# Expert down-projection: weight rows stored consecutively per partition, with the hidden units reordered to match through the up product, lane multiply, transposes and `m_hT` counts

A Trainium2 kernel in raw Bass, reviewed for correctness before it was run.

## The reference

~~~python
import math
import jax, jax.numpy as jnp
from jax import lax
import numpy as np
D_MODEL = 1024
BATCH = 1
SEQ = 256
DEPTH = 2
CHUNK = 64
N_A_LAYERS = DEPTH // 2
N_B_LAYERS = DEPTH - N_A_LAYERS
N_DENSE_LAYERS = (DEPTH + 1) // 2
N_MOE_LAYERS = DEPTH // 2
A_HEADS = 8
A_HEAD_DIM = D_MODEL // A_HEADS
A_WIDTH = A_HEADS * A_HEAD_DIM
A_CONV = 4
A_IN_COLS = 4 * A_WIDTH + 2 * A_HEADS
B_Q_HEADS = 16
B_KV_HEADS = 4
B_HEAD_DIM = 64
B_GROUP = B_Q_HEADS // B_KV_HEADS
WINDOW = 128
WINDOW_CHUNKS = WINDOW // CHUNK
BAND = (WINDOW_CHUNKS + 1) * CHUNK
REL_BUCKETS = 32
REL_MAX_DIST = 128
D_FF = 2816
N_EXPERTS = 8
TOP_K = 2
D_FF_EXPERT = 3584
MOE_BLOCK = 256
EPS = 1e-6
kernel_name = "hybrid_yoco_deltanet_swa_sink_moe"
def rms_norm(x, w):
    xf = x.astype(jnp.float32)
    y = xf * lax.rsqrt(jnp.mean(xf * xf, axis=-1, keepdims=True) + EPS)
    return (y * w.astype(jnp.float32)).astype(x.dtype)
def l2_norm(x):
    xf = x.astype(jnp.float32)
    return xf * lax.rsqrt(jnp.sum(xf * xf, axis=-1, keepdims=True) + EPS)
def causal_depthwise_conv(x, w):
    c = x.shape[-1]
    return lax.conv_general_dilated(
        x, w.astype(x.dtype)[:, None, :], window_strides=(1,),
        padding=((A_CONV - 1, 0),), dimension_numbers=("NWC", "WIO", "NWC"),
        feature_group_count=c)
def gated_delta_rule_chunked(q, k, v, beta, g):
    bsz, L, H, dk = q.shape
    dv = v.shape[-1]
    n = L // CHUNK
    f32 = jnp.float32
    def to_chunks(t):
        return t.astype(f32).reshape(bsz, n, CHUNK, H, -1).transpose(1, 0, 3, 2, 4)
    q, k, v = to_chunks(q), to_chunks(k), to_chunks(v)
    beta = beta.astype(f32).reshape(bsz, n, CHUNK, H).transpose(1, 0, 3, 2)
    g = jnp.cumsum(g.astype(f32).reshape(bsz, n, CHUNK, H).transpose(1, 0, 3, 2), axis=-1)
    tri = jnp.tril(jnp.ones((CHUNK, CHUNK), bool))
    strict = jnp.tril(jnp.ones((CHUNK, CHUNK), bool), -1)
    decay = jnp.exp(jnp.where(tri, g[..., :, None] - g[..., None, :], -jnp.inf))
    k_beta = k * beta[..., None]
    lower = jnp.where(strict, jnp.einsum('nbhid,nbhjd->nbhij', k_beta, k) * decay, 0.0)
    eye = jnp.eye(CHUNK, dtype=f32)
    t_mat = lax.linalg.triangular_solve(eye + lower, jnp.broadcast_to(eye, lower.shape),
                                        left_side=True, lower=True, unit_diagonal=True)
    u = jnp.einsum('nbhij,nbhjd->nbhid', t_mat, v * beta[..., None])
    w = jnp.einsum('nbhij,nbhjd->nbhid', t_mat, k_beta * jnp.exp(g)[..., None])
    attn = jnp.einsum('nbhid,nbhjd->nbhij', q, k) * decay
    g_last = g[..., -1]
    q_dec = q * jnp.exp(g)[..., None]
    k_dec = k * jnp.exp(g_last[..., None] - g)[..., None]
    def step(state, inp):
        qd, kd, u_c, w_c, a_c, gl = inp
        v_new = u_c - jnp.einsum('bhcd,bhde->bhce', w_c, state)
        o_c = jnp.einsum('bhcd,bhde->bhce', qd, state) + jnp.einsum('bhij,bhje->bhie', a_c, v_new)
        state = state * jnp.exp(gl)[..., None, None] + jnp.einsum('bhcd,bhce->bhde', kd, v_new)
        return state, o_c
    s0 = jnp.zeros((bsz, H, dk, dv), f32)
    _, o = lax.scan(step, s0, (q_dec, k_dec, u, w, attn, g_last))
    return o.transpose(1, 0, 3, 2, 4).reshape(bsz, L, H, dv)
def gated_deltanet(hn, w_in, conv_w, a_log, dt_bias, onorm_w, w_out):
    bsz, L, _ = hn.shape
    proj = hn @ w_in
    qkv = jax.nn.silu(causal_depthwise_conv(proj[..., :3 * A_WIDTH], conv_w))
    gate = proj[..., 3 * A_WIDTH:4 * A_WIDTH]
    b_logit = proj[..., 4 * A_WIDTH:4 * A_WIDTH + A_HEADS]
    a_logit = proj[..., 4 * A_WIDTH + A_HEADS:]
    shp = (bsz, L, A_HEADS, A_HEAD_DIM)
    q = l2_norm(qkv[..., :A_WIDTH].reshape(shp)) * (A_HEAD_DIM ** -0.5)
    k = l2_norm(qkv[..., A_WIDTH:2 * A_WIDTH].reshape(shp))
    v = qkv[..., 2 * A_WIDTH:].reshape(shp)
    beta = jax.nn.sigmoid(b_logit.astype(jnp.float32))
    g = -jnp.exp(a_log.astype(jnp.float32)) * jax.nn.softplus(
        a_logit.astype(jnp.float32) + dt_bias.astype(jnp.float32))
    o = gated_delta_rule_chunked(q, k, v, beta, g).astype(hn.dtype)
    o = rms_norm(o, onorm_w) * jax.nn.silu(gate.reshape(shp))
    return o.reshape(bsz, L, A_WIDTH) @ w_out
def shared_kv_band(h, kv_norm_w, w_kv):
    bsz, L, _ = h.shape
    n = L // CHUNK
    kv = rms_norm(h, kv_norm_w) @ w_kv
    half = B_KV_HEADS * B_HEAD_DIM
    def band(t):
        t = t.reshape(bsz, n, CHUNK, B_KV_HEADS, B_HEAD_DIM)
        tp = jnp.pad(t, ((0, 0), (WINDOW_CHUNKS, 0), (0, 0), (0, 0), (0, 0)))
        return jnp.concatenate([tp[:, i:i + n] for i in range(WINDOW_CHUNKS + 1)], axis=2)
    return band(kv[..., :half]), band(kv[..., half:])
def t5_buckets(rel):
    nb = REL_BUCKETS // 2
    max_exact = nb // 2
    ret = jnp.where(rel > 0, nb, 0)
    dist = jnp.abs(rel)
    dist_f = jnp.maximum(dist, 1).astype(jnp.float32)
    large = max_exact + (jnp.log(dist_f / max_exact) / math.log(REL_MAX_DIST / max_exact)
                         * (nb - max_exact)).astype(jnp.int32)
    large = jnp.minimum(large, nb - 1)
    return ret + jnp.where(dist < max_exact, dist, large)
def swa_sink_attention(hn, w_q, sinks, w_o, k_band, v_band, bias):
    bsz, L, _ = hn.shape
    n = L // CHUNK
    q = (hn @ w_q).reshape(bsz, n, CHUNK, B_KV_HEADS, B_GROUP, B_HEAD_DIM) * (B_HEAD_DIM ** -0.5)
    s = jnp.einsum('bnqhgd,bnkhd->bnhgqk', q, k_band).astype(jnp.float32) + bias
    key_chunk = jnp.arange(n)[:, None] - WINDOW_CHUNKS + jnp.arange(BAND)[None, :] // CHUNK
    valid = (key_chunk >= 0)[None, :, None, None, None, :]
    s = jnp.where(valid, s, -jnp.inf)
    sink = sinks.astype(jnp.float32).reshape(B_KV_HEADS, B_GROUP)[:, :, None, None]
    m = jnp.maximum(jnp.max(s, axis=-1, keepdims=True), sink)
    p = jnp.exp(s - m)
    p = p / (jnp.sum(p, axis=-1, keepdims=True) + jnp.exp(sink - m))
    o = jnp.einsum('bnhgqk,bnkhd->bnqhgd', p.astype(v_band.dtype), v_band)
    return o.reshape(bsz, L, B_Q_HEADS * B_HEAD_DIM) @ w_o
def swiglu(hn, w_gate, w_up, w_down):
    return (jax.nn.silu(hn @ w_gate) * (hn @ w_up)) @ w_down
def moe_swiglu(hn, router_w, w_gate, w_up, w_down):
    bsz, L, d = hn.shape
    t = bsz * L
    a = t * TOP_K
    xt = hn.reshape(t, d)
    logits = (xt @ router_w).astype(jnp.float32)
    top_logit, top_idx = lax.top_k(logits, TOP_K)
    gate = jax.nn.softmax(top_logit, axis=-1)
    e_flat = top_idx.reshape(-1)
    tok_flat = jnp.arange(a, dtype=jnp.int32) // TOP_K
    w_flat = gate.reshape(-1)
    order = jnp.argsort(e_flat)
    se = e_flat[order]
    counts = jnp.bincount(e_flat, length=N_EXPERTS)
    g_start = jnp.cumsum(counts) - counts
    p_counts = (counts + MOE_BLOCK - 1) // MOE_BLOCK * MOE_BLOCK
    p_end = jnp.cumsum(p_counts)
    p_start = p_end - p_counts
    dest = p_start[se] + jnp.arange(a) - g_start[se]
    n_blocks = -(-a // MOE_BLOCK) + N_EXPERTS
    n_slots = n_blocks * MOE_BLOCK
    slot_tok = jnp.full((n_slots,), t, jnp.int32).at[dest].set(tok_flat[order])
    slot_w = jnp.zeros((n_slots,), jnp.float32).at[dest].set(w_flat[order])
    blk_e = jnp.minimum(jnp.searchsorted(p_end, jnp.arange(n_blocks) * MOE_BLOCK, side='right'),
                        N_EXPERTS - 1)
    x_pad = jnp.concatenate([xt, jnp.zeros((1, d), xt.dtype)], axis=0)
    xb = x_pad[slot_tok].reshape(n_blocks, MOE_BLOCK, d)
    def expert_block(args):
        xblk, e = args
        return (jax.nn.silu(xblk @ w_gate[e]) * (xblk @ w_up[e])) @ w_down[e]
    yb = lax.map(expert_block, (xb, blk_e)).reshape(n_slots, d)
    out = jnp.zeros((t + 1, d), jnp.float32).at[slot_tok].add(yb.astype(jnp.float32) * slot_w[:, None])
    return out[:t].astype(hn.dtype).reshape(bsz, L, d)
def setup_inputs(seed: int = 0) -> dict:
    key = jax.random.key(seed)
    ks = iter(jax.random.split(key, 32))
    f32 = jnp.float32
    def nrm(shape, scale):
        return jax.random.normal(next(ks), shape, f32) * scale
    def gain(shape):
        return 1.0 + nrm(shape, 0.02)
    dt = jnp.exp(jax.random.uniform(next(ks), (N_A_LAYERS, A_HEADS), f32,
                                    math.log(1e-3), math.log(1e-1)))
    return {
        "x": nrm((BATCH, SEQ, D_MODEL), 1.0),
        "attn_norm_w": gain((DEPTH, D_MODEL)),
        "ffn_norm_w": gain((DEPTH, D_MODEL)),
        "a_w_in": nrm((N_A_LAYERS, D_MODEL, A_IN_COLS), D_MODEL ** -0.5),
        "a_conv_w": nrm((N_A_LAYERS, A_CONV, 3 * A_WIDTH), A_CONV ** -0.5),
        "a_a_log": jnp.log(jax.random.uniform(next(ks), (N_A_LAYERS, A_HEADS), f32, 1.0, 16.0)),
        "a_dt_bias": dt + jnp.log(-jnp.expm1(-dt)),
        "a_onorm_w": gain((N_A_LAYERS, A_HEAD_DIM)),
        "a_w_out": nrm((N_A_LAYERS, A_WIDTH, D_MODEL), A_WIDTH ** -0.5),
        "kv_norm_w": gain((D_MODEL,)),
        "w_kv": nrm((D_MODEL, 2 * B_KV_HEADS * B_HEAD_DIM), D_MODEL ** -0.5),
        "b_w_q": nrm((N_B_LAYERS, D_MODEL, B_Q_HEADS * B_HEAD_DIM), D_MODEL ** -0.5),
        "b_sinks": nrm((N_B_LAYERS, B_Q_HEADS), 0.5),
        "b_w_o": nrm((N_B_LAYERS, B_Q_HEADS * B_HEAD_DIM, D_MODEL), (B_Q_HEADS * B_HEAD_DIM) ** -0.5),
        "rel_bias": nrm((REL_BUCKETS, B_Q_HEADS), 0.5),
        "ffn_w_gate": nrm((N_DENSE_LAYERS, D_MODEL, D_FF), D_MODEL ** -0.5),
        "ffn_w_up": nrm((N_DENSE_LAYERS, D_MODEL, D_FF), D_MODEL ** -0.5),
        "ffn_w_down": nrm((N_DENSE_LAYERS, D_FF, D_MODEL), D_FF ** -0.5),
        "moe_router": nrm((N_MOE_LAYERS, D_MODEL, N_EXPERTS), D_MODEL ** -0.5),
        "moe_w_gate": nrm((N_MOE_LAYERS, N_EXPERTS, D_MODEL, D_FF_EXPERT), D_MODEL ** -0.5),
        "moe_w_up": nrm((N_MOE_LAYERS, N_EXPERTS, D_MODEL, D_FF_EXPERT), D_MODEL ** -0.5),
        "moe_w_down": nrm((N_MOE_LAYERS, N_EXPERTS, D_FF_EXPERT, D_MODEL), D_FF_EXPERT ** -0.5),
        "final_norm_w": gain((D_MODEL,)),
    }
def reference(x, attn_norm_w, ffn_norm_w, a_w_in, a_conv_w, a_a_log, a_dt_bias, a_onorm_w,
              a_w_out, kv_norm_w, w_kv, b_w_q, b_sinks, b_w_o, rel_bias, ffn_w_gate, ffn_w_up,
              ffn_w_down, moe_router, moe_w_gate, moe_w_up, moe_w_down, final_norm_w):
    rel = (jnp.arange(BAND)[None, :] - WINDOW_CHUNKS * CHUNK) - jnp.arange(CHUNK)[:, None]
    bias = rel_bias[t5_buckets(rel)].astype(jnp.float32)
    bias = bias.transpose(2, 0, 1).reshape(B_KV_HEADS, B_GROUP, CHUNK, BAND)
    h = x
    k_band = v_band = None
    for i in range(DEPTH):
        hn = rms_norm(h, attn_norm_w[i])
        if i < N_A_LAYERS:
            h = h + gated_deltanet(hn, a_w_in[i], a_conv_w[i], a_a_log[i], a_dt_bias[i],
                                   a_onorm_w[i], a_w_out[i])
        else:
            j = i - N_A_LAYERS
            h = h + swa_sink_attention(hn, b_w_q[j], b_sinks[j], b_w_o[j], k_band, v_band, bias)
        hn = rms_norm(h, ffn_norm_w[i])
        if i % 2 == 0:
            h = h + swiglu(hn, ffn_w_gate[i // 2], ffn_w_up[i // 2], ffn_w_down[i // 2])
        else:
            h = h + moe_swiglu(hn, moe_router[i // 2], moe_w_gate[i // 2], moe_w_up[i // 2],
                               moe_w_down[i // 2])
        if i == N_A_LAYERS - 1:
            k_band, v_band = shared_kv_band(h, kv_norm_w, w_kv)
    return rms_norm(h, final_norm_w)
_drawn_inputs = setup_inputs
def setup_inputs(seed=0):
    import zlib
    import numpy as np
    out = dict(_drawn_inputs(seed))
    spreads = {}
    factors = {'kv_norm_w': 4.477, 'b_sinks': 40.213, 'final_norm_w': 7.971}
    for name, (base, spread) in spreads.items():
        noise = np.random.default_rng([zlib.crc32(name.encode()), seed]).standard_normal(out[name].shape)
        drawn = base * np.exp(spread * noise) if base else spread * noise
        out[name] = __import__('jax').numpy.asarray(drawn.astype(out[name].dtype))
    for name, factor in factors.items():
        out[name] = (out[name] * factor).astype(out[name].dtype)
    return out
~~~

## The kernel before

This version passed the check below.

Parts that the change does not touch are left out, as marked.

~~~python
import math
from contextlib import ExitStack
import numpy as np
import concourse.bass as bass
from concourse import mybir
F32 = mybir.dt.float32
F32R = mybir.dt.float32r
I32 = mybir.dt.int32
U32 = mybir.dt.uint32
ALU = mybir.AluOpType
ACT = mybir.ActivationFunctionType
AX = mybir.AxisListType
P = 128
T, D = 256, 1024
NT, KT = T // P, D // P
C = 64
NC = T // C
H, DH = 8, 128
JP = H // 2
NU = NT * H
CONV = 4
QH, KVH, HD = 16, 4, 64
PAIRS = QH // 2
BAND = 3 * C
BUCKETS, MAX_DIST = 32, 128
RELS = BAND + C - 1
FF, FS = 2816, 256
E, TOPK = 8, 2
FE, ES = 3584, 512
NF, NE = FF // FS, FE // ES
COLS = [2, 3, 0, 1, 4, 5, 6, 7]
LANE = 32
BLOCK = 3 * LANE
WIDE = 2 * 512
OVER = TOPK * T // (BLOCK + 1)
RING = 7
ITEMS = E + OVER
EPS = 1e-6
LEVELS = 6
def bucket_table():
# ... lines 41 to 47 left out
    large = np.minimum(large, nb - 1)
    return np.where(rel > 0, nb, 0) + np.where(dist < exact, dist, large)
def constants():
    parts, at, off = [], {}, 0
# ... lines 52 to 63 left out
    add("token", r[:, None] + np.array([[-T, P - T]]))
    add("spare_quarter", 4 * (T + LANE * np.arange(3)[None, :] + (r % LANE)[:, None]) + (r // LANE)[:, None])
    add("minus_half", np.full((P, 2 * NU), -0.5))
    add("ones", np.ones((P, P)))
# ... lines 68 to 84 left out
    add("bucket_hot", hot)
    return np.ascontiguousarray(np.concatenate(parts, axis=1).astype(np.float32)), at
class Chain:
    def __init__(self, eng, sem):
# ... lines 89 to 99 left out
def trunk(nc, ins, consts, cat, out):
    ctx = ExitStack()
    with ctx:
        def sb(name, shape, dt=F32):
            return ctx.enter_context(nc.sbuf_tensor(name, shape, dt))
        def sem(name):
            return ctx.enter_context(nc.semaphore(name))
# ... lines 107 to 127 left out
        def rounded(name, words, at):
            return nc.alloc_sbuf_tensor_at(name, [P, words], F32R, offset=at)
        whi = [rounded(f"weights_hi{k}", 4096, ws0 + 4 * o_) for k, o_ in enumerate((20480, 16384, 8192))]
        wlo = [rounded(f"weights_lo{k}", 4096, ws0 + 4 * o_) for k, o_ in enumerate((24576, 12288, 4096))]
# ... lines 132 to 148 left out
        bank = [ctx.enter_context(nc.psum_tensor(f"bank{k}", [P, 512], F32)) for k in range(8)]
        xn_rows = nc.dram_tensor("xn_rows", (T + P, D), F32, kind="Internal").ap()
        h_rows = nc.dram_tensor("h_rows", (T + P, D), F32, kind="Internal").ap()
        bias_rows = nc.dram_tensor("bias_rows", (QH, RELS + 1), F32, kind="Internal")
        def K(name):
            o, n = cat[name]
            return cst[:, o:o + n]
        def view(t, off, *dims):
            n = 1
# ... lines 158 to 160 left out
            if len(dims) == 2:
                return v.rearrange("p (a b) -> p a b", b=dims[1])
            if len(dims) == 3:
                return v.rearrange("p (a b c) -> p a b c", b=dims[1], c=dims[2])
            return v
        def rstd_of(k):
            return k if k < 3 else k - 1
        def many(ap, n):
            return ap.unsqueeze(1).to_broadcast([ap.shape[0], n, ap.shape[1]])
        def wide(ap, n):
            return ap.unsqueeze(2).to_broadcast([ap.shape[0], ap.shape[1], n])
        g8 = [view(s, 0, KT, 512) for s in slot]
        r4 = [view(s, 0, 4, WIDE) for s in ring]
# ... lines 174 to 195 left out
        U = view(ws, 25088, NU, C)
        aT = view(ws, 26112, NU, C)
        S = view(ws, 27136, H, DH)
# ... lines 199 to 217 left out
        PT = view(ws, 3072, 3, T)
        ye = view(ws, 3840, 3, 256)
        e_act = view(ws, 0, 3, 512)
        hT = [view(ws, 4608 + 768 * k, 3, 256) for k in range(2)]
        e_hid = view(ws, 6144, 3, 512)
        xe = view(xt[:, :, :].rearrange("p k t -> p (k t)"), 0, KT, BLOCK)
        xn_quarters = xn_rows.rearrange("r (q c) -> (r q) c", q=4)
        h_quarters = h_rows.rearrange("r (q c) -> (r q) c", q=4)
        xg_e = view(xn[:, 0, :], 0, 3, 256)
        xe_by_lane = xe[:, :, :].rearrange("p (q two) (b l) -> p two b q l", two=2, l=LANE)
        ss = view(sm, 352, 5, NT, 2)
        rs = view(sm, 12, 6, NT)
# ... lines 230 to 323 left out
        m_gh, m_gu, m_da, m_d = (sem(n) for n in ("m_gh", "m_gu", "m_da", "m_d"))
        m_act, m_hid, m_hT, m_y, m_sc, m_h = (sem(n) for n in ("m_act", "m_hid", "m_hT", "m_y", "m_sc", "m_h"))
        s_out = sem("s_out")
        s_first_f = sem("s_first_f")
        PRE = [3, 3, 3]
        PRE_A = [n + NF for n in PRE]
        RING_PRE = [0, PRE_A[2] + 1, PRE_A[0] + 2, 0, PRE_A[1] + 2, 0, 0]
        w_in, conv_w = ins["a_w_in"], ins["a_conv_w"]
        NATIVE = {0: 0, 2: 1, 4: 2}
        first_gate = view(slot[1], KT * FS, KT, FS)
        class Mlp:
            def __init__(self, g, u, t, d, act, hid, hT, hTl, first, cols):
                self.g, self.u, self.t, self.d, self.act, self.hid, self.hT, self.hTl = g, u, t, d, act, hid, hT, hTl
                self.first, self.cols = first, cols
        ffn = Mlp(f_g, f_u, f_t, f_d, f_act, f_hid, f_hT, f_hTl, 0, KT * FS)
        def in_ring(i, at):
            k = (at + 4) % RING
            return k, 48 * i + 16 * (RING_PRE[k] + at // RING + (2 if k in (6, 0, 1, 2) else 1))
        turned_to = (5, 7, 6, 1)
        scatter_at = ((0, 1, 2, 5), (6, 7, 3, 4))
        added_to = ((5, 7), (6, 3))
        score_at = [(0, 0), (0, 128), (1, 0), (2, 0)]
        def half_cols(ap, lv, odd):
            return ap.rearrange("p u (a two b) -> p u a two b", two=2, b=1 << lv)[:, :, :, odd, :]
        block = ctx.enter_context(nc.Block())
        def cols(w, c0, n):
            return w[:, c0:c0 + n].rearrange("(k p) n -> p k n", p=P)
        @block.sync
        def _(sp):
            sp.dma_start(h[:, :, :], ins["x"][0].rearrange("(t p) d -> p t d", p=P)).then_inc(s_x, 16)
            def load(k, dst, src, free=None, count=0):
                if free is not None:
                    sp.wait_ge(free, count)
                sp.dma_start(dst, src).then_inc(loaded[k], 16)
            sp.wait_ge(s_const, 16)
            for c in range(10):
                w, c0 = (w_in[0], 512 * COLS[c]) if c < 8 else (ins["a_w_out"][0], 512 * (c - 8))
                if c == 0:
                    sp.dma_start(g8[0][:, 0:4, :], cols(w[0:D // 2], c0, 512)).then_inc(s_w0, 16)
                    load(0, g8[0][:, 4:8, :], cols(w[D // 2:D], c0, 512))
                elif c < 3:
                    load(c, g8[c], cols(w, c0, 512))
                elif c < 9:
                    load(c % 3, g8[c % 3], cols(w, c0, 512), s_proj, 4 * (c - 3) + 4)
                else:
                    load(c % 3, g8[c % 3], cols(w, c0, 512), s_gate_mm, 2)
            wg, wu, wd = ins["ffn_w_gate"][0], ins["ffn_w_up"][0], ins["ffn_w_down"][0]
            gf = [view(s, 0, KT, FS) for s in slot]
            df = view(slot[2], 0, 2, D)
            def ffn_gu(k, w, s, free, count):
                load(k, gf[k], w[:, bass.ds(s * FS, FS)].rearrange("(k p) n -> p k n", p=P), free, count)
            def ffn_d(s, free, count):
                load(2, df, wd[bass.ds(s * FS, FS), :].rearrange("(k p) n -> p k n", p=P), free, count)
            ffn_gu(1, wu, 0, s_wmm, 2)
            sp.dma_start(first_gate, cols(wg, 0, FS)).then_inc(s_first_f, 16)
            ffn_gu(1, wu, 1, w_lo[1], 2)
            ffn_d(0, s_wo_mm, 3)
            ffn_gu(0, wg, 1, s_wo_mm, 4)
            with sp.Fori(2, NF) as s:
                ffn_gu(0, wg, s, w_lo[0], 2 * s)
                ffn_gu(1, wu, s, w_lo[1], 2 * s)
                ffn_d(s - 1, w_lo[2], 2 * s - 2)
            ffn_d(NF - 1, w_lo[2], 2 * NF - 2)
            load(0, g8[0], cols(ins["w_kv"], 0, 512), w_lo[0], 2 * NF)
            load(1, g8[1], cols(ins["b_w_q"][0], 0, 512), w_lo[1], 2 * NF)
            load(2, g8[2], cols(ins["b_w_q"][0], 512, 512), w_lo[2], 2 * NF)
            mg, mu, md = ins["moe_w_gate"][0], ins["moe_w_up"][0], ins["moe_w_down"][0]
            load(0, g8[0], cols(ins["b_w_o"][0], 0, 512), s_vmm2, 2)
            load(1, g8[1], cols(ins["b_w_o"][0], 512, 512), s_qmm, 2)
            def e_load(k, dst, src, free, count):
                sp.wait_ge(free, count)
                if not isinstance(count, int):
                    sp.sem_inc(m_turn, 1)
                sp.dma_start(dst, src).then_inc(ring_in[k], 16)
            def e_in(w, x, f, hf):
                return w[bass.ds(x, 1), hf * 512:hf * 512 + 512, f * WIDE:(f + 1) * WIDE].rearrange(
                    "e (k p) n -> p (e k) n", p=P)
            def e_in_last(w, x):
                return w[bass.ds(x, 1), :, 3 * WIDE:FE].rearrange("e (k p) n -> p (e k) n", p=P)
            def e_back(x, r):
                return md[bass.ds(x, 1), r * 512:r * 512 + 512, :].rearrange("e (k p) n -> p (e k) n", p=P)
            sp.sem_inc(m_d, 1)
            e_load(6, r4[6], e_in(mg, 0, 0, 0), s_qmm, 4)
            e_load(0, r4[0], e_in(mu, 0, 0, 0), s_qmm, 4)
            e_load(1, r4[1], e_in(mg, 0, 0, 1), s_qmm, 4)
            e_load(2, r4[2], e_in(mu, 0, 0, 1), s_aw, 3)
            e_load(4, r4[4], e_in(mg, 0, 1, 0), s_aw, 4)
            e_load(5, r4[5], e_in(mu, 0, 1, 0), s_aw, 4)
            for t in range(NT):
                sp.wait_ge(s_h, 8 + 2 * t + 2)
                sp.dma_start(h_rows[t * P:(t + 1) * P, :], h[:, t, :]).then_inc(s_rows, 16)
            sp.dma_start(h_rows[T:T + P, :], h[:, 0, :]).then_inc(s_rows, 16)
            for t in range(NT):
                sp.wait_ge(s_xn, 4 * 3 + 2 * t + 2)
                sp.dma_start(xn_rows[t * P:(t + 1) * P, :], xn[:, t, :]).then_inc(s_rows, 16)
            sp.dma_start(xn_rows[T:T + P, :], xn[:, 0, :]).then_inc(s_rows, 16)
            def e_loads(i, e):
                e_load(6, r4[6], e_in(mg, e, 1, 1), m_gh, 3 * i + 1)
                e_load(0, r4[0], e_in(mu, e, 1, 1), m_gh, 3 * i + 1)
                e_load(1, r4[1], e_back(e, 0), m_gu, 12 * i + 3)
                e_load(2, r4[2], e_back(e, 1), m_gu, 12 * i + 3)
                e_load(3, r4[3], e_in(mg, e, 2, 0), m_d, 4 * i + 1)
                e_load(4, r4[4], e_in(mu, e, 2, 0), m_gh, 3 * i + 2)
                e_load(5, r4[5], e_in(mg, e, 2, 1), m_gh, 3 * i + 2)
                e_load(6, r4[6], e_in(mu, e, 2, 1), m_gu, 12 * i + 6)
                e_load(0, r4[0], e_back(e, 2), m_gu, 12 * i + 6)
                e_load(1, r4[1], e_back(e, 3), m_da, 3 * i + 1)
                e_load(2, r8[2], e_in_last(mg, e), m_d, 4 * i + 2)
                e_load(3, r8[3], e_in_last(mu, e), m_gh, 3 * i + 3)
                e_load(4, r4[4], e_back(e, 4), m_gh, 3 * i + 3)
                e_load(5, r4[5], e_back(e, 5), m_gu, 12 * i + 9)
            def e_next(i, e, e1):
                e_load(6, r4[6], e_in(mg, e1, 0, 0), m_gu, 12 * i + 9)
                e_load(0, r4[0], e_in(mu, e1, 0, 0), m_da, 3 * i + 2)
                e_load(1, r4[1], e_in(mg, e1, 0, 1), m_d, 4 * i + 3)
                e_load(2, r4[2], e_in(mu, e1, 0, 1), m_gu, 12 * i + 12)
                e_load(3, r4[3], e_back(e, 6), m_gu, 12 * i + 12)
                e_load(4, r4[4], e_in(mg, e1, 1, 0), m_da, 3 * i + 3)
                e_load(5, r4[5], e_in(mu, e1, 1, 0), m_d, 4 * i + 4)
            for i in range(E - 2):
                e_loads(i, i)
                e_next(i, i, i + 1)
            sp.wait_ge(s_items, 1)
            n_more = sp.value_load(n_item[0:1, 0:1], min_val=E - 1, max_val=ITEMS - 1)
            with sp.Fori(E - 2, n_more) as i:
                e = sp.value_load(e_item[0:1, bass.ds(i, 1)], min_val=0, max_val=E - 1)
                e1 = sp.value_load(e_item[0:1, bass.ds(i + 1, 1)], min_val=0, max_val=E - 1)
                e_loads(i, e)
                e_next(i, e, e1)
            e_loads(n_more, E - 1)
            e_load(3, r4[3], e_back(E - 1, 6), m_gu, n_more * 12 + 12)
            for t in range(NT):
# ... lines 456 to 461 left out
        def _(pool):
# ... lines 463 to 501 left out
            for k in (1, 2, 4):
                norm_rstd(k)
                if k == 1:
                    pool.wait_ge(s_browc, 1)
                    pool.dma_start(bias_rows.ap(), view(ws, 18432, RELS + 1)[0:QH, :]).then_inc(s_bdram, 16)
                    pool.wait_ge(s_bdram, 16)
                    for hp in range(2):
                        pool.dma_start(biasR[hp * C:(hp + 1) * C, :, :],
                                       bass.AP(tensor=bias_rows, offset=hp * (RELS + 1),
                                               ap=[[1, C], [2 * (RELS + 1), PAIRS], [1, BAND]])).then_inc(s_bR, 16)
            pool.sem_inc(m_free, 1)
            pool.wait_ge(s_rows, 16 * 6)
            pool.wait_ge(s_items, 1)
            n_more = pool.value_load(n_item[0:1, 0:1], min_val=E - 1, max_val=ITEMS - 1)
            with pool.Fori(0, n_more) as i:
                pool.wait_ge(m_next, i * 2 + 4)
                pool.sem_inc(m_turn, 1)
                for b in range(3):
                    pool.indirect_dma_start(out=xg_e[:, b, :], out_offset=None, in_=xn_quarters[:, :],
                                            in_offset=bass.IndirectOffsetOnAxis(ap=quarter_row[0][:, b:b + 1], axis=0),
                                            compute_op=ALU.bypass).then_inc(m_rows, 16)
                pool.wait_ge(m_y, i * 3 + 3)
                pool.wait_ge(m_now, i + 1)
                pool.sem_inc(m_turn, 1)
                for b in range(3):
                    pool.indirect_dma_start(out=h_quarters[:, :],
                                            out_offset=bass.IndirectOffsetOnAxis(ap=quarter_row[1][:, b:b + 1], axis=0),
                                            in_=ye[:, b, :], in_offset=None, compute_op=ALU.add).then_inc(m_added, 16)
                pool.wait_ge(m_added, i * 48 + 48)
# ... lines 531 to 534 left out
        def _(act):
# ... lines 536 to 551 left out
            def turned(k, groups=range(4)):
                if k not in NATIVE:
                    for g in groups:
                        t, q = divmod(g, 2)
                        act.wait_ge(s_tp, 4 * rstd_of(k) + g + 1)
                        act.activation(view(xth, 0, KT, T)[:, 4 * q:4 * q + 4, t * P:(t + 1) * P],
                                       bank[6 + q][:, :].rearrange("p (a b) -> p a b", b=P),
                                       ACT.Copy).then_inc(s_xth, 1)
                    return
                for g in (g for g in groups if g % 2 == 0):
                    act.wait_ge(s_tp, 4 * rstd_of(k) + g + 1)
# ... lines 563 to 699 left out
            def hid_round(m, s, to=hTh):
                act.wait_ge(m.t, s + 1)
                act.activation(to[:, :], bank[2][:, :], ACT.Copy).then_inc(m.hT, 1)
            def f_hid_round(s, last=False):
                act.wait_ge(f_hid, s + 1)
# ... lines 705 to 810 left out
            def gathered(n):
                act.wait_ge(m_gath, n * 2 + 1)
                act.activation(xe_by_lane[:, 0], view(bank[7], 0, 3, 4, LANE), ACT.Copy).then_inc(m_X, 1)
            def e_silu(s, n=512):
                for b in range(3):
                    act.wait_ge(m_gu, s * 3 + (b + 1))
                    act.activation(e_act[0:C, b, 0:n], bank[b][C:P, 0:n], ACT.Silu).then_inc(m_act, 1)
            def lanes_turned():
                act.wait_ge(m_gath, n_more * 2 + 3)
# ... lines 820 to 855 left out
        def _(dve):
            link = Chain(dve, vch)
            def norm_x(k, t):
# ... lines 859 to 862 left out
                if k == 2:
                    for q in range(2):
                        c = slice(q * 512, (q + 1) * 512)
                        dve.tensor_scalar(xn[:, t, c], h[:, t, c], rs[:, r, t:t + 1], None, ALU.mult).then_inc(s_xn, 1)
                    return
                for q in range(2):
                    c = slice(q * 512, (q + 1) * 512)
# ... lines 870 to 1109 left out
            def hid_rest(m, s, hi=hTh, to=hTl):
                dve.wait_ge(m.hT, s + 1)
                dve.tensor_tensor(to[:, :], bank[2][:, :], hi[:, :].bitcast(F32), ALU.subtract).then_inc(m.hTl, 1)
            def f_hid_rest(s, hi=hTh, to=hTl):
# ... lines 1114 to 1220 left out
            def top_two(t):
# ... lines 1222 to 1230 left out
                dve.tensor_tensor(sel[:, t, :], oh1[:, t, :], oh2[:, t, :], ALU.add).then_inc(s_selr, 1)
            lanes = K("iota")[:, 0:BLOCK].rearrange("p (b l) -> p b l", l=LANE).unsqueeze(2).to_broadcast([P, 3, 4, LANE])
            def in_lanes(t):
                return Pq[:, t, :, :].rearrange("p b (q l) -> p b q l", l=LANE)
            add_h(0, s_aw, 0, (0, 1, 2, 3), 8)
            turned(4, [0])
            norm_x(4, 0)
            add_half(1, 0, s_aw, 0, (0, 1, 2, 3))
            top_two(0)
            add_half(1, 1, s_aw, 0, (0, 1, 2, 3))
            turned(4, [1])
            top_two(1)
            norm_x(4, 1)
            dve.wait_ge(s_selr, 2)
            dve.tensor_tensor(gt[:, :, 1], top8[:, :, 1], top8[:, :, 0], ALU.subtract).then_inc(s_gd, 1)
            dve.wait_ge(s_posmm, 1)
            link(dve.scalar_tensor_tensor(out=pos, in0=view(bank[4], 0, NT, 8), scalar=1.0, in1=sel,
                                          op0=ALU.add, op1=ALU.mult))
            link(dve.tensor_scalar(pos, pos, -1.0, None, ALU.add))
            for t in range(NT):
                dve.tensor_scalar(in_lanes(t), lanes, pos[:, t, 0:1], None, ALU.is_equal).then_inc(m_P, 1)
            dve.tensor_tensor(slot_rhs[:, :, 0], K("token"), pos[:, :, 0], ALU.subtract).then_inc(m_P, 1)
            dve.wait_ge(s_ge, 1)
            link(dve.tensor_scalar(den2[:, :, 0], gt[:, :, 1], 1.0, None, ALU.add))
            link(dve.reciprocal(gt[:, :, 0], den2[:, :, 0]))
            link(dve.tensor_tensor(gt[:, :, 1], gt[:, :, 1], gt[:, :, 0], ALU.mult))
            link(dve.tensor_tensor(oh1, oh1, wide(gt[:, :, 0], 8), ALU.mult))
            link(dve.tensor_tensor(oh2, oh2, wide(gt[:, :, 1], 8), ALU.mult))
            link(dve.tensor_tensor(wgt, oh1, oh2, ALU.add))
            dve.tensor_copy(slot_rhs[:, :, 1], wgt[:, :, 0]).then_inc(m_P, 1)
            def one_hot(n):
                dve.wait_ge(m_slot, n)
                link(dve.tensor_copy(posc, posi[:, :, bass.ds(n, 1)].rearrange("p a b -> p (a b)")))
                for t in range(NT):
                    dve.tensor_scalar(in_lanes(t), lanes, posc[:, t:t + 1], None, ALU.is_equal).then_inc(m_P, 1)
                dve.tensor_tensor(slot_rhs[:, :, 0], K("token"), posc, ALU.subtract).then_inc(m_P, 1)
                dve.tensor_copy(slot_rhs[:, :, 1:2], wi[:, :, bass.ds(n + 1, 1)]).then_inc(m_P, 1)
            def slots(n):
                dve.wait_ge(m_slot, n + 1)
                by_lane = view(bank[5], 0, 3, 2)
                dve.scalar_tensor_tensor(out=quarter_row[0][:, :], in0=by_lane[:, :, 0], scalar=4.0,
                                         in1=K("spare_quarter"), op0=ALU.mult, op1=ALU.add).then_inc(m_next, 1)
                dve.tensor_copy(w_next, by_lane[:, :, 1]).then_inc(m_next, 1)
            def advance(i):
                dve.wait_ge(m_free, i + 1)
                dve.wait_ge(m_next, i * 2 + 2)
                link(dve.tensor_copy(quarter_row[1][:, :], quarter_row[0][:, :]))
                dve.tensor_copy(w_now, w_next).then_inc(m_now, 1)
                dve.wait_ge(m_now, i + 1)
            def gathered(n):
                dve.wait_ge(m_gath, n * 2 + 2)
                dve.tensor_copy(xe_by_lane[:, 1], view(bank[6], 0, 3, 4, LANE)).then_inc(m_X, 1)
            def e_hidden(s, k, n=512, first=False):
                def turned(b):
                    dve.wait_ge(m_hid, s * 3 + (b + 1))
                    blocks = e_hid[0:C, b, 0:n].rearrange("p (j u l) -> p u j l", u=2, l=LANE)
                    for u in range(2):
                        dve.transpose(hT[k][C * u:C * u + C, b, 0:n // 2].rearrange("p (j l) -> p j l", l=LANE),
                                      blocks[:, u]).then_inc(m_hT, 1)
                for b in range(3):
                    dve.wait_ge(m_act, s * 3 + (b + 1))
                    if not first:
                        dve.wait_ge(m_hT, s * 6 + (2 * b - 4))
                    dve.tensor_tensor(e_hid[0:C, b, 0:n], e_act[0:C, b, 0:n], bank[b][0:C, 0:n],
                                      ALU.mult).then_inc(m_hid, 1)
                    if b:
                        turned(b - 1)
                turned(2)
            def scattered(n):
                dve.wait_ge(s_hback, 16)
                link(dve.tensor_copy(wcur, wi[:, :, bass.ds(n, 1)].rearrange("p a b -> p (a b)")))
                for t in range(NT):
                    for q in range(4):
                        dve.wait_ge(m_sc, 4 * t + q + 1)
                        hs = h[:, t, q * 256:q * 256 + 256]
                        dve.scalar_tensor_tensor(out=hs, in0=bank[scatter_at[t][q]][:, 0:256], scalar=wcur[:, t:t + 1], in1=hs,
                                                 op0=ALU.mult, op1=ALU.add).then_inc(m_h, 1)
            def item_out(i, last=False):
                dve.wait_ge(m_d, i * 4 + 5)
                if last:
                    dve.wait_ge(m_free, i + 1)
                    dve.tensor_copy(ye[:, 2, :], bank[4][:, 0:256]).then_inc(m_y, 1)
                else:
                    dve.tensor_scalar(ye[:, 2, :], bank[4][:, 0:256], w_now[:, 2:3], None, ALU.mult).then_inc(m_y, 1)
            def item(i, last=False, first=False):
                s0 = i * 4
                if not first:
                    item_out(i - 1)
                if not last:
                    one_hot(i + 1)
                e_hidden(s0 + 1, 1)
                if not last:
                    advance(i)
                    slots(i + 1)
                e_hidden(s0 + 2, 0)
                e_hidden(s0 + 3, 1, 256)
                if not last:
                    gathered(i + 1)
                    e_hidden(s0 + 4, 0)
            gathered(0)
            slots(0)
            link(dve.tensor_copy(cnt, bank[3][:, 0:8]))
            for k in range(2):
                link(dve.tensor_scalar(over[:, k * E:(k + 1) * E], cnt, float((k + 1) * BLOCK), None, ALU.is_gt))
            link(dve.tensor_reduce(nover, over[:, 0:2 * E], AX.X, ALU.add))
            for k in range(1, 2 * E + 1):
                link(dve.tensor_tensor(rank[:, k:k + 1], rank[:, k - 1:k], over[:, k - 1:k], ALU.add))
            link(dve.tensor_copy(ei[:, 0:8], K("iota")[:, 0:8]))
            link(dve.tensor_copy(posi[:, :, 0:8], pos))
            link(dve.tensor_copy(wi[:, :, 1:9], wgt))
            for k in range(OVER + 1):
                c = E - 1 + k
                link(dve.tensor_scalar(ohk, rank, float(k), None, ALU.is_equal))
                link(dve.tensor_tensor(ohk, ohk, over, ALU.mult))
                link(dve.tensor_tensor(oh8, ohk[:, 0:E], ohk[:, E:2 * E], ALU.add))
                link(dve.tensor_reduce(nx1, oh8, AX.X, ALU.add))
# ... lines 1347 to 1375 left out
        def _(pe):
# ... lines 1377 to 1402 left out
            def tail_columns(n):
                for kt in range(KT):
                    for hp in range(2):
                        m = pe.matmul(tail[hp * C:hp * C + C, n, :], xt[:, kt, n * C:n * C + C],
                                      wtail[:, kt, hp:16:2], start=kt == 0, stop=kt == KT - 1)
                return m
            pe.wait_ge(s_tlin, 16)
            tail_columns(0)
# ... lines 1411 to 1417 left out
            def product(dst, ah, al, bh, bl, start, stop):
                pe.matmul(dst, ah, bh, start=start, stop=False, skip_group_check=True)
                pe.matmul(dst, ah, bl, start=False, stop=False, skip_group_check=True)
                return pe.matmul(dst, al, bh, start=False, stop=stop, skip_group_check=True)
            def qkv_tile(c, j, half):
                wh, wl = view(qhi[(c + 1) % 2], 0, KT, 512), view(qlo[c % 3], 0, KT, 512)
# ... lines 1424 to 1430 left out
            def qkv(c):
                if c == 0:
                    pe.wait_ge(s_x0l, 2)
                    for half in range(2):
                        pe.wait_ge((q_lop, q_lo)[half], 1)
                        for j in range(4):
                            qkv_tile(0, j, half)
                    return
                for j in range(4):
                    pe.wait_ge(s_conv, 4 * (c - 1) + j + 1)
# ... lines 1441 to 1644 left out
            def f_tile(k, s, t):
                wh, wl = view(whi[k], 0, KT, FS), view(wlo[k], 0, KT, FS)
                for kt in range(KT):
# ... lines 1648 to 1650 left out
                    m = product(bank[k][:, t * FS:(t + 1) * FS], xh[:, kt, c], xl[:, kt, c], wh[:, kt, :],
                                wl[:, kt, :], kt == 0, kt == KT - 1)
                return m
            def f_proj(k, s, done, free, at=0):
                wh, wl = view(whi[k], at, KT, FS), view(wlo[k], at, KT, FS)
# ... lines 1656 to 1848 left out
                                      xt[:, kt, t * P + par * C:t * P + par * C + C], router[:, kt, :],
                                      start=kt == 0, stop=kt == KT - 1)
                m.then_inc(s_log, 1)
            pe.wait_ge(s_selr, 1)
            pe.matmul(bank[3][:, 0:8], K("ones"), sel[:, 0, :], start=True, stop=False)
            pe.wait_ge(s_selr, 2)
            pe.matmul(bank[4][:, 0:16], K("before"), sel.rearrange("p a b -> p (a b)"), start=True, stop=False,
                      skip_group_check=True)
            pe.matmul(bank[4][:, 8:16], K("ones"), sel[:, 0, :], start=False, stop=True,
                      skip_group_check=True).then_inc(s_posmm, 1)
            pe.matmul(bank[3][:, 0:8], K("ones"), sel[:, 1, :], start=False, stop=True)
            def first_gather():
                pe.wait_ge(s_xn, 4 * 3 + 4)
                for two in range(2):
                    for q in range(4):
                        kt = 2 * q + two
                        for t in range(NT):
                            m = pe.matmul(view(bank[7 - two], 0, 3, 4, LANE)[:, :, q, :], xn[:, t, kt * P:(kt + 1) * P],
                                          Pq[:, t, :, 0:LANE], start=t == 0, stop=t == NT - 1)
                    m.then_inc(m_gath, 1)
            def slots(n):
                pe.wait_ge(m_P, n * 4 + 4)
                for b in range(3):
                    for t in range(NT):
                        m = pe.matmul(bank[5][:, 2 * b:2 * b + 2], Pq[:, t, b, :], slot_rhs[:, t, :],
                                      start=t == 0, stop=t == NT - 1)
                m.then_inc(m_slot, 1)
            def turn_rows(i):
                pe.wait_ge(m_rows, i * 48 + 48)
                for two in range(2):
                    for b in range(3):
                        m = pe.transpose(bank[7 - two][:, b * P:(b + 1) * P], xg_e[:, b, two * P:(two + 1) * P], ident)
                    m.then_inc(m_gath, 1)
            def turn_lanes():
                for b in range(3):
                    for t in range(NT):
                        m = pe.transpose(bank[7 - b // 2][:, (b % 2) * T + t * P:(b % 2) * T + (t + 1) * P], Pq[:, t, b, :],
                                         ident)
                m.then_inc(m_gath, 1)
            def scatter(i):
                pe.wait_ge(m_X, i * 2 + 3)
                pe.wait_ge(m_y, i * 3 + 3)
                for t in range(NT):
                    for b in range(3):
                        for q in range(4):
                            r = slice(LANE * q, LANE * q + LANE)
                            m = pe.matmul(bank[scatter_at[t][q]][:, 0:256], PT[r, b, t * P:(t + 1) * P], ye[r, b, :],
                                          start=b == 0, stop=b == 2)
                            if b == 2:
                                m.then_inc(m_sc, 1)
            def in_lane(ap, q):
                return ap.rearrange("p (j q l) -> p q j l", q=2, l=LANE)[:, q]
            def by_block(ap):
                return ap.rearrange("p (j l) -> p j l", l=LANE)
            def e_up(i, at, s, first=False):
                for hf in range(2):
                    (kg, ng), (ku, nu) = in_ring(i, at + 2 * hf), in_ring(i, at + 2 * hf + 1)
                    pe.wait_ge(ring_in[kg], ng)
                    pe.wait_ge(ring_in[ku], nu)
                    for kt in range(4):
                        for b in range(3):
                            if hf == 0 and kt == 0 and not first:
                                pe.wait_ge(m_hid, s * 3 + (b - 2))
                            for g in range(4):
                                m = pe.matmul(by_block(bank[b][LANE * g:LANE * g + LANE, :]),
                                              xe[:, 4 * hf + kt, LANE * b:LANE * b + LANE],
                                              in_lane(r4[(ku, kg)[g // 2]][:, kt, :], g % 2),
                                              start=hf == 0 and kt == 0, stop=hf == 1 and kt == 3,
                                              skip_group_check=True)
                            if hf == 1 and kt == 3:
                                m.then_inc(m_gu, 1)
                    if hf == 0:
                        m.then_inc(m_gh, 1)
            def e_up_last(i, at, s):
                (kg, ng), (ku, nu) = in_ring(i, at), in_ring(i, at + 1)
                pe.wait_ge(ring_in[kg], ng)
                pe.wait_ge(ring_in[ku], nu)
                for kt in range(KT):
                    for b in range(3):
                        if kt == 0:
                            pe.wait_ge(m_hid, s * 3 + (b - 2))
                        for g in range(4):
                            m = pe.matmul(by_block(bank[b][LANE * g:LANE * g + LANE, 0:256]),
                                          xe[:, kt, LANE * b:LANE * b + LANE], in_lane(r8[(ku, kg)[g // 2]][:, kt, :], g % 2),
                                          start=kt == 0, stop=kt == KT - 1, skip_group_check=True)
                        if kt == KT - 1:
                            m.then_inc(m_gu, 1)
            def e_down(i, at, s, h, start=False, stop=False):
                pe.wait_ge(m_hT, s * 6 + 6)
                for hf in range(1 if stop else 2):
                    k, n = in_ring(i, at + hf)
                    pe.wait_ge(ring_in[k], n)
                    for j in range(4):
                        r = slice((4 * hf + j) * LANE, (4 * hf + j + 1) * LANE)
                        for b in range(3):
                            for q in range(4):
                                m = pe.matmul(bank[3 + b // 2][LANE * q:LANE * q + LANE, (b % 2) * 256:(b % 2) * 256 + 256],
                                              hT[h][:, b, r], r4[k][:, j, q * 256:(q + 1) * 256],
                                              start=start and hf == 0 and j == 0 and b != 1, stop=stop and j == 3,
                                              skip_group_check=True)
                    m.then_inc(m_d if hf or stop else m_da, 1)
            def item(i, last=False, first=False):
                s0 = i * 4
                if not first:
                    e_down(i - 1, 20, s0 - 1, 1, stop=True)
                e_up(i, 0, s0 + 1)
                pe.wait_ge(m_free, i + 1)
                e_down(i, 4, s0, 0, start=True)
                if not last:
                    slots(i + 1)
                e_up(i, 6, s0 + 2)
                e_down(i, 10, s0 + 1, 1)
                if last:
                    turn_lanes()
                e_up_last(i, 12, s0 + 3)
                if not last:
                    turn_rows(i)
                e_down(i, 14, s0 + 2, 0)
                if not last:
                    pe.wait_ge(m_X, i * 2 + 4)
                    e_up(i, 16, s0 + 4)
            pe.wait_ge(m_P, 2)
            first_gather()
            slots(0)
            pe.wait_ge(m_X, 2)
            e_up(0, -5, 0, first=True)
            for i in range(E - 2):
                item(i, first=i == 0)
            pe.wait_ge(s_items, 1)
            n_more = pe.value_load(n_item[0:1, 0:1], min_val=E - 1, max_val=ITEMS - 1)
            with pe.Fori(E - 2, n_more) as i:
                item(i)
            item(n_more, last=True)
            e_down(n_more, 20, n_more * 4 + 3, 1, stop=True)
            scatter(n_more)
def kernel(**inputs):
    import concourse.bacc as bacc
    from concourse.bass_utils import run_bass_kernel_spmd as run
    nc = bacc.Bacc("TRN2", target_bir_lowering=False, num_devices=1)
    arrays, aps = {}, {}
    for n, a in inputs.items():
        a = np.ascontiguousarray(a)
        arrays["in_" + n] = a
        aps[n] = nc.dram_tensor("in_" + n, a.shape, mybir.dt.from_np(a.dtype), kind="ExternalInput").ap()
    table, at = constants()
    arrays["in_consts"] = table
    consts = nc.dram_tensor("in_consts", table.shape, F32, kind="ExternalInput").ap()
    out = nc.dram_tensor("out", (1, T, D), F32, kind="ExternalOutput").ap()
    trunk(nc, aps, consts, at, out)
    return run(nc, [arrays], core_ids=[0]).results[0]["out"]
~~~

## The change

The down-projection weights of each expert are loaded so that every partition receives four consecutive rows of a 512-row piece. Each partition then reads one 16 KiB run of DRAM instead of four runs of 4 KiB. To match, hidden unit 512r + 4p + j must reach partition p, column group j of `hT`. The up product therefore deals its columns to the two lane groups in runs of 128, the gate multiply writes its result permuted within each run, and the 32×32 transposes work on one 512-unit piece and one partition half at a time. The `m_hT` counts become 12 per step, and the half-width step increments by two to keep that rate.

~~~diff
--- before.py
+++ after.py
@@ -400,9 +400,9 @@
                     "e (k p) n -> p (e k) n", p=P)
             def e_in_last(w, x):
                 return w[bass.ds(x, 1), :, 3 * WIDE:FE].rearrange("e (k p) n -> p (e k) n", p=P)
             def e_back(x, r):
-                return md[bass.ds(x, 1), r * 512:r * 512 + 512, :].rearrange("e (k p) n -> p (e k) n", p=P)
+                return md[bass.ds(x, 1), r * 512:r * 512 + 512, :].rearrange("e (p k) n -> p (e k) n", p=P)
             sp.sem_inc(m_d, 1)
             e_load(6, r4[6], e_in(mg, 0, 0, 0), s_qmm, 4)
             e_load(0, r4[0], e_in(mu, 0, 0, 0), s_qmm, 4)
             e_load(1, r4[1], e_in(mg, 0, 0, 1), s_qmm, 4)
@@ -1282,18 +1282,21 @@
                 dve.tensor_copy(xe_by_lane[:, 1], view(bank[6], 0, 3, 4, LANE)).then_inc(m_X, 1)
             def e_hidden(s, k, n=512, first=False):
                 def turned(b):
                     dve.wait_ge(m_hid, s * 3 + (b + 1))
-                    blocks = e_hid[0:C, b, 0:n].rearrange("p (j u l) -> p u j l", u=2, l=LANE)
-                    for u in range(2):
-                        dve.transpose(hT[k][C * u:C * u + C, b, 0:n // 2].rearrange("p (j l) -> p j l", l=LANE),
-                                      blocks[:, u]).then_inc(m_hT, 1)
+                    blocks = e_hid[0:C, b, 0:n].rearrange("p (r u j l) -> p r u j l", u=2, j=4, l=LANE)
+                    for r in range(n // 256):
+                        for u in range(2):
+                            dve.transpose(hT[k][C * u:C * u + C, b, r * P:(r + 1) * P].rearrange("p (j l) -> p j l", l=LANE),
+                                          blocks[:, r, u]).then_inc(m_hT, 512 // n)
                 for b in range(3):
                     dve.wait_ge(m_act, s * 3 + (b + 1))
                     if not first:
-                        dve.wait_ge(m_hT, s * 6 + (2 * b - 4))
-                    dve.tensor_tensor(e_hid[0:C, b, 0:n], e_act[0:C, b, 0:n], bank[b][0:C, 0:n],
-                                      ALU.mult).then_inc(m_hid, 1)
+                        dve.wait_ge(m_hT, s * 12 + (4 * b - 8))
+                    by_row = [x.rearrange("p (g l j) -> p g l j", l=LANE, j=4)
+                              for x in (e_act[0:C, b, 0:n], bank[b][0:C, 0:n])]
+                    dve.tensor_tensor(e_hid[0:C, b, 0:n].rearrange("p (g j l) -> p g l j", l=LANE, j=4), by_row[0],
+                                      by_row[1], ALU.mult).then_inc(m_hid, 1)
                     if b:
                         turned(b - 1)
                 turned(2)
             def scattered(n):
@@ -1896,11 +1899,11 @@
                                           start=b == 0, stop=b == 2)
                             if b == 2:
                                 m.then_inc(m_sc, 1)
             def in_lane(ap, q):
-                return ap.rearrange("p (j q l) -> p q j l", q=2, l=LANE)[:, q]
+                return ap.rearrange("p (j q l) -> p q j l", q=2, l=P)[:, q]
             def by_block(ap):
-                return ap.rearrange("p (j l) -> p j l", l=LANE)
+                return ap.rearrange("p (j l) -> p j l", l=P)
             def e_up(i, at, s, first=False):
                 for hf in range(2):
                     (kg, ng), (ku, nu) = in_ring(i, at + 2 * hf), in_ring(i, at + 2 * hf + 1)
                     pe.wait_ge(ring_in[kg], ng)
@@ -1933,9 +1936,9 @@
                                           start=kt == 0, stop=kt == KT - 1, skip_group_check=True)
                         if kt == KT - 1:
                             m.then_inc(m_gu, 1)
             def e_down(i, at, s, h, start=False, stop=False):
-                pe.wait_ge(m_hT, s * 6 + 6)
+                pe.wait_ge(m_hT, s * 12 + 12)
                 for hf in range(1 if stop else 2):
                     k, n = in_ring(i, at + hf)
                     pe.wait_ge(ring_in[k], n)
                     for j in range(4):
~~~

## The check

The check is the build for the chip, then a run in the instruction-level simulator with its race detector on. The run must end, and the outputs must be finite and agree with the reference within bounds. The ways it can end:

A. it passes
B. a data race: two accesses to the same memory (SBUF, PSUM or DRAM) that nothing orders, a PSUM bank conflict among them
C. a semaphore race: a wait that different increments can meet, or an increment or clear that is not ordered with a wait and can change what the wait sees
D. deadlock or hang: instructions wait on each other for ever, whether the build finds the cycle, the simulator stops, or the run times out
E. NaN or inf turns up in an output or on the way
F. wrong values: finite, but they differ from the reference by more than the check allows
G. a read of memory that was never written or still holds another tile's data, or an access out of bounds
H. the build refuses the kernel: no space, an operand or instruction that the hardware rules do not allow, or a check of the builder such as low-precision accumulation
I. the chip stops the program with an error

## The review, before the run

**Layout, the main risk.**
- `e_back` with `"e (p k) n -> p (e k) n"` puts row 4p+k of a 512-row piece at `r4[k_ring][p, k, :]`. `e` has size 1, so the group `(e k)` merges as it did before.
- `e_down` uses `hT[h][:, b, r]` with `r` starting at `(4*hf+j)*LANE` against `r4[k][:, j, ...]`. It therefore needs `hT[p, b, 128*hf + 32*j + tok]` to hold hidden unit 512·hf + 4p + j.

Tracing forward:
- `in_lane` with `l=P` sends f = 256g + 128q + c to partition group q, column 128g + c. `by_block` keeps that order in the bank. Gate and up use the same helper, so `e_silu` remains column-aligned.
- The multiply reads column 128g + 4l + j and writes column 128g + 32j + l. That column then holds f = 256g + 128q + 4l + j.
- `blocks` splits the column as 256r + 128u + 32j + l, so g = 2r + u. The unit is f = 512r + 4(64u + 32q + l) + j.
- The block transpose writes partition 64u + 32q + l, column 128r + 32j + tok. With p = 64u + 32q + l this is 512r + 4p + j, exactly what `e_down` needs.

**Half-width step (n=256).** `in_lane` on 512 columns gives two runs of 128 per lane group, so g takes 0 and 1, r is 0 and u is 0 or 1. This covers 512 units, matching `e_back(e, 6)` and `range(1 if stop else 2)`.

**`m_hT` counts.**
- For n=512 there are 2·2 transposes per block at +1, which is 4. For n=256 there are 2 transposes at +2, again 4. A step is therefore 12 either way.
- `e_down` waits for `s * 12 + 12`, the end of step s.
- Before overwriting `e_hid[b]`, step s needs block b of step s−1: 12(s−1) + 4(b+1) = 12s − 8 + 4b, which is the new wait. Only the vector engine increments this semaphore, in order, and every wait sits on a block boundary.
- At most 13 items of 4 steps give 624.
- All the tensor-engine code that waits on `m_hT` is in view and updated. A wait in the omitted scalar-engine lines would be stale, but `e_silu` waits only on `m_gu`.

**Buffers in flight.**
- `hT[k]` of step s−2 is read by `e_down(s−2)`, which the tensor engine issues before `e_up(s)`. The transposes of step s follow `m_hid`, which follows `m_act` and `m_gu` of step s. That order is unchanged.
- `bank[b]` is protected by the unchanged `pe.wait_ge(m_hid, s * 3 + (b - 2))`.
- `e_hid` read-after-write is covered by `dve.wait_ge(m_hid, s * 3 + (b + 1))`.
- The ring order and `in_ring` counts do not change, and each `e_back` still fills the same 4×1024 slot and stays inside 3584 rows.

**Operand rules.**
- The multiply has three free dimensions on each operand. The Trainium skill's page on DVE scalar operands gives the tensor-tensor layout three 3-D patterns, so it fits.
- Only one input is in PSUM, and the output is fp32 in SBUF.
- Each transpose has shape [64, 4, 32], which the old n=256 step already used.
- The moving operand is [128, 4, 128], still 512 columns and one bank.

**Numerics.** Only the grouping of fp32 sums in the down product changes. Routing is decided before it.

**Least trusted place.** `.then_inc(m_hT, 512 // n)` gives +2 on a compute instruction, where every other visible compute increment is +1. The Trainium skill's overview states that compute semaphores increment by 1, which could mean a builder refusal. The first such transpose also directly follows a wait. The increment takes a value argument, and DMAs already pass 16 through it. Nothing in the code shows a refusal, so this stays the main residual risk.

Chances: A 0.84, B 0.02, C 0.02, D 0.02, E 0.005, F 0.03, G 0.01, H 0.05, I 0.005.

Forecast: A

## The result

The version passed the check. It also gave the right result on a Trainium2 chip.

## Which parts matter

Each of these was run through the same check:

- the change without its part at lines 1286 to 1289 (from `blocks = e_hid[0:C, b, 0:n].rearrange("p (j u l) -> p u j l", u=2, l=L`) of the kernel before: deadlocked ("DeadlockException: Deadlock detected! / simulate(): machine quiescent with 18 timeline(s) still parked — deadlock: /   core 0 I-1354: parked on SemWait { wait: SyncWait { sync_type: semaphore, id: 244, ant_name: Some("m_gu"), wait_mode: sem_ge_imm, wait_value: Some(7), wait_reg: None }, receive_overhead_ns: 8 }")
- the change without its part at lines 1293 to 1295 (from `dve.wait_ge(m_hT, s * 6 + (2 * b - 4))`) of the kernel before: failed with a data race ("RaceCondition: Single-core race (core 0) / WRITE(ws_54) without proper synchronization with prior op READ(ws_54) which is DVE instruction #641, but this WRITE is only synchronized with DVE instructions through #640. / Prior Instruction I-2803 : DVE StreamTranspose wait:S[m_hid]>=8 out=[dt.float32@ws_54_set+4864:[[28672, 64], [1, 128]]] in=[dt.float32@ws_54_set+6656:[[28672, 64], [1, 128]]]  update:S[m_hT]++1")
- the change without its part at lines 1937 to 1937 (from `pe.wait_ge(m_hT, s * 6 + 6)`) of the kernel before: failed with a data race ("RaceCondition: Single-core race (core 0) / READ(ws_54) without proper synchronization with prior op WRITE(ws_54) which is DVE instruction #606, but this READ is only synchronized with DVE instructions through #603. / Prior Instruction I-2744 : DVE StreamTranspose wait:S[m_hid]>=3 out=[dt.float32@ws_54_set+5120:[[28672, 64], [1, 128]]] in=[dt.float32@ws_54_set+7168:[[28672, 64], [1, 128]]]  update:S[m_hT]++1")

## Why

**Layout.** Four orderings must agree. `e_back` with `"e (p k) n -> p (e k) n"` puts row 4p + k of a 512-row piece at partition p, group k. `in_lane` and `by_block` with `l=P` put unit 256g + 128q + c in lane group q, column 128g + c.

The multiply reads column 128g + 4l + j and writes column 128g + 32j + l. With g = 2r + u, the transpose sends that to partition 64u + 32q + l, column 128r + 32j plus the token lane. That is unit 512r + 4p + j, which `e_down` multiplies by `r4[k][:, j, ...]` in its pass `hf` = r. Keeping `(k p)` in `e_back`, or `l=LANE` in both `in_lane` and `by_block`, would pair hidden units with the wrong weight rows and give finite wrong values (not run).

**The increments of `m_hT`.** A full step now issues four transposes per block at +1. The half step issues two at `512 // n` = 2. Both give 12 per step.

With the old transposes left in, a step gives 6. On the tensor engine, `e_down(i, 4, s0, 0, start=True)` of the first item stands before `e_up(i, 6, s0 + 2)`, and it waits for 12. On the vector engine, step 1 waits for 12 + 4 − 8 = 8 before its block 1 multiply, and its own first transposes come only after that multiply. So `m_hT` stays at 6 and both engines stop.

The printed waiter, `m_gu` at 7, fits the scalar engine's `e_silu` for step 2, block 0, since 2·3 + 1 = 7. It waits on the `e_up` that the tensor engine cannot reach. It is a consequence, and the shortage of `m_hT` is the cause.

**Transposes before the product.** `pe.wait_ge(m_hT, s * 12 + 12)` makes `e_down` wait for all of step s. With the old wait, step 0 passes at 6, the second transpose of block 1. The run says the read is synchronized "only" through #603 and collides with #606. Counting on, #604 and #605 finish block 1 and #606 is the first transpose of block 2. Its output at +5120 is `hT[0]` at 4608 plus 2·256.

**Transposes before `e_hid` is overwritten.** The new wait at s·12 + 4b − 8 is the count after block b of step s − 1. With the old wait and multiply left in, the unsynchronized read is a transpose that waits for `m_hid` at 8, which is step 2, block 1. Its input at +6656 is `e_hid` at 6144 plus 512.

The message as printed does not name the writer; the write that fits is the multiply of block 1 of step 3. The old wait there asks for 3·6 − 2 = 16, and steps 0 and 1 have already given 24, where 32 is needed. Vector-engine program order alone did not satisfy the race detector. Between steps 2 and 3 of an item nothing else stands, while the other step boundaries of the first item have `link` or further waits; that this is why the earlier steps were not reported is inferred.

**The half step.** With +1 in place of `512 // n`, step 3 would give 6. `e_down` for that step would wait for 48 with 42 reached, and step 4 would wait for 44 at its block 1 (not run).

**What stays open.** The part left out in the second run holds both the wait and the multiply, and that run stopped on the race, so it says nothing of the permutation. `e_back`, `in_lane` and `by_block` were not left out in any run. The layout rests on the derivation and on the full version's correct result. No timing is shown.

## On a chip

The version also gave the right result on a Trainium2 chip, so the increments of 2 on vector instructions and the permuted operands worked there with these inputs. The Trainium skill's VectorE page says that consecutive vector instructions do not by themselves make a dependent read safe. One correct run shows no fault, but the ordering rests on the `m_hT` and `m_hid` waits in the code.

## The review in hindsight

The forecast was right. Two steps decided it: the full trace from column 128g + 4l + j to unit 512r + 4p + j, and the count of 12 per step set against both forms of wait. All three runs with a part left out failed on the `m_hT` increments or waits that the review counted, one by deadlock and two by races.

The place it trusted least, the +2 from `.then_inc(m_hT, 512 // n)`, proved harmless: the build, the simulator and the chip accepted it. Its reading of the increment rule as a possible builder refusal was too cautious, though it was marked as residual.

The review spoke of overwriting `e_hid[b]` correctly but did not say at which step boundary a missing wait would show. Between steps 2 and 3 of an item no other code stands, and the second run's race was there.

## What to carry to other kernels

When a change alters how many instructions signal a semaphore, recount every wait on it, on every engine. In the runs here, old increments under new waits deadlocked, and old waits over new increments raced. A printed waiter in a deadlock may be downstream, so trace back to the wait whose count cannot be reached. Waits between instructions of one engine must be recounted too, because the race in the second run, as worked out above, is a vector write against an earlier vector read.
